# A change to a kernel

A Trainium2 kernel in Tile. Each change is traced through the code before it is run; then its result is given, and at the end why.

## The inputs

From the reference program:

~~~python
D_MODEL = 1024
BATCH = 1
SEQ = 256
DEPTH = 2
GRID_W = 64
CTX_LEN = 256
N_BRANCH = 4
BRANCH_W = D_MODEL // 2
HG_HEADS = 4
HG_DIM = BRANCH_W // HG_HEADS
HG_CHUNK = 64
DA_HEADS = 4
DA_QK_DIM = BRANCH_W // (2 * DA_HEADS)
DA_V_DIM = BRANCH_W // DA_HEADS
Q_BLOCK = 128
ROPE_BASE = 10000.0
ROPE_AXIS_DIM = DA_QK_DIM // 2
CV_WIDTH = 31
SC_WIDTH = 3
MOE_GROUPS = 4
MOE_EXPERTS_PER_GROUP = 8
MOE_EXPERTS = MOE_GROUPS * MOE_EXPERTS_PER_GROUP
MOE_TOP_K = 2
MOE_FF = D_MODEL // 2
MOE_ROW_BLOCK = 128
ADA_CHUNKS = 6
EPS = 1e-6
IN_SPLIT_WIDTHS = (BRANCH_W,) * 8 + (2 * BRANCH_W,) + (BRANCH_W,) * 3 + (D_MODEL,) * N_BRANCH
IN_WIDTH = 13 * BRANCH_W + N_BRANCH * D_MODEL
kernel_name = "hybrid_flow_backbone"
_drawn_inputs = setup_inputs
def setup_inputs(seed: int = 0) -> dict:
    key = jax.random.key(seed)
    ks = jax.random.split(key, 32)
    D, W = D_MODEL, BRANCH_W
    def nrm(i, shape, scale):
        return jax.random.normal(ks[i], shape, jnp.float32) * scale
    return {
        "x": nrm(0, (BATCH, SEQ, D), 1.0),
        "c": nrm(1, (BATCH, D), 1.0),
        "ctx": nrm(2, (BATCH, CTX_LEN, D), 1.0),
        "c_ctx": nrm(3, (D,), 1.0),
        "ada_w": nrm(4, (DEPTH, D, ADA_CHUNKS * D), 0.5 * D ** -0.5),
        "ada_b": nrm(5, (DEPTH, ADA_CHUNKS * D), 0.02),
        "norm1_g": 1.0 + nrm(6, (DEPTH, D), 0.05),
        "norm2_g": 1.0 + nrm(7, (DEPTH, D), 0.05),
        "w_in": nrm(8, (DEPTH, D, IN_WIDTH), D ** -0.5),
        "w_branch": nrm(9, (DEPTH, N_BRANCH, W, D), W ** -0.5),
        "w_out": nrm(10, (DEPTH, D, D), D ** -0.5),
        "hg_lb_logits": nrm(11, (DEPTH, 2, W), 0.5),
        "hg_norm_g": 1.0 + nrm(12, (DEPTH, W), 0.05),
        "da_lambda": nrm(13, (DEPTH, 4, DA_QK_DIM), 0.1),
        "da_norm_g": 1.0 + nrm(14, (DEPTH, DA_V_DIM), 0.05),
        "cv_dw_w": nrm(15, (DEPTH, CV_WIDTH, W), CV_WIDTH ** -0.5),
        "cv_dw_b": nrm(16, (DEPTH, W), 0.02),
        "cv_ln_g": 1.0 + nrm(17, (DEPTH, W), 0.05),
        "cv_ln_b": nrm(18, (DEPTH, W), 0.02),
        "sc_w": nrm(19, (DEPTH, SC_WIDTH, W), SC_WIDTH ** -0.5),
        "moe_w_grp": nrm(20, (DEPTH, D, MOE_GROUPS), D ** -0.5),
        "moe_b_grp": nrm(21, (DEPTH, MOE_GROUPS), 0.01),
        "moe_w_exp": nrm(22, (DEPTH, D, MOE_EXPERTS), D ** -0.5),
        "moe_b_exp": nrm(23, (DEPTH, MOE_EXPERTS), 0.01),
        "moe_w_gate": nrm(24, (DEPTH, MOE_EXPERTS, D, MOE_FF), D ** -0.5),
        "moe_w_up": nrm(25, (DEPTH, MOE_EXPERTS, D, MOE_FF), D ** -0.5),
        "moe_w_down": nrm(26, (DEPTH, MOE_EXPERTS, MOE_FF, D), MOE_FF ** -0.5),
        "final_g": 1.0 + nrm(27, (D,), 0.05),
    }
def setup_inputs(seed=0):
    import zlib
    import numpy as np
    out = dict(_drawn_inputs(seed))
    spreads = {}
    factors = {'hg_norm_g': 7.339,
     'da_lambda': 8.0,
     'da_norm_g': 4.05,
     'cv_dw_b': 5.434,
     'cv_ln_g': 3.886,
     'cv_ln_b': 8.0,
     'moe_b_grp': 46.975,
     'moe_b_exp': 23.147,
     'norm2_g': 2.965}
    for name, (base, spread) in spreads.items():
        noise = np.random.default_rng([zlib.crc32(name.encode()), seed]).standard_normal(out[name].shape)
        drawn = base * np.exp(spread * noise) if base else spread * noise
        out[name] = jnp.asarray(drawn.astype(out[name].dtype))
    for name, factor in factors.items():
        out[name] = (out[name] * factor).astype(out[name].dtype)
    return out
~~~

## The kernel

This version passes the check below. Parts that the changes do not touch are left out, as marked.

~~~python
import math
from contextlib import ExitStack
import numpy as np
import concourse.bass as bass
import concourse.tile as tile
from concourse import mybir
from concourse._compat import with_exitstack
F32 = mybir.dt.float32
F32R = mybir.dt.float32r
I32 = mybir.dt.int32
I8 = mybir.dt.int8
AF = mybir.ActivationFunctionType
ALU = mybir.AluOpType
AX = mybir.AxisListType
P = 128
D = 1024
W = 512
NL = 256
NC_ = 256
NT = NL + NC_
KD = D // P
DEPTH = 2
EPS = 1e-6
GRID_W = 64
FF = 512
NE = 32
TAPS = 31
PAD = 15
BASE = 8
# ... lines 30 to 40 stand in the diff
RING = 4
NORMED = 2
MODUL = 6
LAG = (1, 2)
DAY = ((0, 1), (0, 1))
FIRSTC = (2 * W, 0, W, 3 * W)
SPLITAT = (0, 3, 6)
# ... lines 48 to 54 stand in the diff
PAR = (3, 2)
MAIN = (1, 1)
SIDE = (1.2, 1)
# ... lines 58 to 63 stand in the diff
    cols = []
    for d in range(2):
        t = np.arange(P)[None, :]
        cols.append(((s // BASE == t // BASE) & ((s <= t) if d == 0 else (s >= t))).astype(f))
        for m in LEVELS:
            tc_ = np.arange(64)[None, :]
            p = tc_ // m
            cols.append((s // m == (2 * p if d == 0 else 2 * p + 1)).astype(f))
    masks = np.concatenate(cols, axis=1)
    ident = np.eye(P, dtype=f)
    ustrict = np.triu(np.ones((P, P), f), 1)
    n = np.arange(NL)
    row, col = (n // GRID_W).astype(f), (n % GRID_W).astype(f)
    inv = (f(10000.0) ** (-np.arange(0, 32, 2, dtype=f) / f(32))).astype(f)
    ar, ac = row[:, None] * inv, col[:, None] * inv
    ang = np.concatenate([ar, ar, ac, ac], axis=-1).astype(f)
    cos = np.concatenate([np.cos(ang).T, np.cos(ang).T], axis=0).astype(f)
    sin = np.concatenate([np.sin(ang).T, np.sin(ang).T], axis=0).astype(f)
    rot = np.zeros((P, P), f)
    for b in range(4):
        for j in range(16):
            rot[b * 32 + 16 + j, b * 32 + j] = -1.0
            rot[b * 32 + j, b * 32 + 16 + j] = 1.0
    e = np.arange(NE, dtype=f)
    misc = np.zeros((P, 64), f)
    misc[:, 0:4] = 4 - np.arange(4)
# ... lines 90 to 98 stand in the diff
    sum4 = np.zeros((P, 14), f)
    for v in range(2):
        sum4[v::32, v] = 1.0
# ... lines 102 to 112 stand in the diff
VCOL = {}
_o = 0
for _n, _w in (("norm1_g", 8), ("norm2_g", 8), ("ada_b", 48), ("hg_norm_g", 4), ("da_norm_g", 1), ("cv_dw_b", 4),
               ("cv_ln_g", 4), ("cv_ln_b", 4), ("sc_w", 12), ("cv_dw_w", 4 * TAPS), ("hg_lb_logits", 8)):
# ... lines 117 to 119 left out
def packed(inp):
    def cols(v):
        return v.reshape(-1, P).T
    per = [np.concatenate([cols(inp[n][l]) for n in VCOL], axis=1) for l in range(DEPTH)]
    head = [cols(inp[n]) for n in ("c", "c_ctx", "final_g")]
    vecs = np.concatenate(head + per, axis=1)
    rep = [inp["da_lambda"].reshape(1, -1)]
    for l in range(DEPTH):
        rep += [inp["moe_b_grp"][l][None], inp["moe_b_exp"][l][None]]
    rep = np.broadcast_to(np.concatenate(rep, axis=1), (P, DEPTH * (4 * 64 + 36)))
    wr = np.concatenate([inp["moe_w_grp"], inp["moe_w_exp"]], axis=2).reshape(DEPTH, KD, P, 36).transpose(2, 0, 1, 3)
    xT = np.concatenate([inp["x"][0], inp["ctx"][0]], axis=0).T.reshape(KD, P, NT).transpose(1, 0, 2)
    return {n: np.ascontiguousarray(v) for n, v in (("vecs", vecs), ("rep", rep), ("wr", wr), ("xT", xT))}
class Chunk:
    def __init__(self, src, kt, cols):
        self.src, self.kt, self.cols, self.tile = src, kt, cols, None
class Half:
    def __init__(self, chunk, sel, mm):
        self.chunk, self.sel, self.mm = chunk, sel, mm
        self.pre = self.post = None
class Net:
# ... lines 141 to 145 left out
        self.ex = None
# ... lines 147 to 152 left out
        self.parts = {}
# ... lines 154 to 156 left out
    def name(self, p):
        self.n += 1
        return f"{p}{self.n}"
# ... lines 160 to 168 left out
    def pool(self, st, name, bufs):
        return st.enter_context(self.tc.tile_pool(name=name, bufs=bufs, reuse_waits="tile"))
    def ps(self, tag):
        return self.psum.tile([P, 512], F32, tag=tag, name=self.name(tag), bufs=self.banks[tag])
# ... lines 173 to 176 left out
    def copy(self, out, in_, eng=None):
        if eng is None:
            self.flip ^= 1
            eng = "v" if self.flip else "a"
        if eng == "v":
            self.nc.vector.tensor_copy(out, in_)
        else:
            self.nc.scalar.copy(out, in_)
    def setup(self):
# ... lines 186 to 193 left out
        lo, hi = CO["sum4"]
        nc.scalar.dma_start(cst[:, lo:hi], a["consts"][:, lo:hi])
        self.k = {n: cst[:, lo:hi] for n, (lo, hi) in CO.items() if hi <= nk}
        self.ident = self.k["ident"]
        ones = self.c([P, P], "ones")
        nc.vector.memset(ones, 1.0)
        self.ones = ones
# ... lines 201 to 224 left out
    def load_rest(self):
        nc, a = self.nc, self.a
        nk, ns = CO["masks"][0], CO["sum4"][0]
# ... lines 228 to 238 left out
    def setup_rest(self):
# ... lines 240 to 251 left out
        pr = self.w2([P, DEPTH, 2, 64])
        s2 = self.c([P, DEPTH, 2], "lamx")
        for l in range(DEPTH):
            nc.gpsimd.tensor_tensor(pr[:, l], self.lv[:, l, :, 0, :], self.lv[:, l, :, 1, :], op=ALU.mult)
        nc.vector.tensor_reduce(s2, pr, axis=AX.X, op=ALU.add)
        nc.scalar.activation(s2, s2, AF.Exp)
        for l in range(DEPTH):
            lam = self.c([P, 1], f"lam{l}")
            li = 0.8 - 0.6 * math.exp(-0.3 * l)
            nc.vector.tensor_tensor(lam, s2[:, l, 1:2], s2[:, l, 0:1], op=ALU.subtract)
            nc.vector.tensor_scalar(lam, lam, -li, None, op0=ALU.add)
            self.lam.append((lam, li))
        lg = [self.vec[l]["hg_lb_logits"] for l in range(DEPTH)]
# ... lines 265 to 267 left out
        nc.vector.tensor_tensor(e0[:, 0], lg[0], m, op=ALU.subtract)
        nc.vector.tensor_tensor(e0[:, 1], lg[1], m, op=ALU.subtract)
# ... lines 270 to 273 left out
        nc.vector.tensor_tensor(e0[:, 1], e0[:, 1], m, op=ALU.mult)
        lb = self.c([P, 8], "lb1")
        nc.vector.tensor_tensor(lb, e0[:, 0], e0[:, 1], op=ALU.add)
        nc.vector.tensor_tensor(lb, lb, e0[:, 0], op=ALU.subtract)
# ... lines 278 to 284 stand in the diff
            ring.append(ring.pop(0))
# ... lines 286 to 292 stand in the diff
            self.winc[l, c0] = Chunk(self.a["w_in"][l][:, c0:c0 + 256], KD, 256)
        return self.winc[l, c0]
    def preload(self, l):
        for c0 in FIRSTC[:RING]:
            c = self.win(l, c0)
            c.tile = self.chunk(c.src, c.kt, c.cols)
    def split(self, raw):
        hi = self.sp.tile([P, 4, 256], F32R, tag="hi", name=self.name("hi"))
        lo = self.sp.tile([P, 4, 256], F32R, tag="lo", name=self.name("lo"))
        self.nc.scalar.copy(hi, raw)
        self.nsplit += 1
        eng = self.nc.gpsimd if self.pool_every and self.nsplit % self.pool_every == 0 else self.nc.vector
        eng.tensor_tensor(lo, raw, hi.bitcast(F32), op=ALU.subtract)
        return hi, lo
    def split_act(self, t, n, eng=None):
        hi, lo = self.w2([P, n], F32R), self.w2([P, n], F32R)
        self.nc.scalar.copy(hi, t)
        (eng or self.nc.gpsimd).tensor_tensor(lo, t, hi.bitcast(F32), op=ALU.subtract)
        return hi, lo
    def ada_units(self, l, part, cb):
        nc = self.nc
        c0 = part * D + cb * 512
        st = {}
        def half(kh):
            def mm(raw):
                if kh == 0:
# ... lines 319 to 329 left out
                q = self.ps("aux")
# ... lines 331 to 346 left out
    def ada_group(self, l, part, nb):
# ... lines 348 to 350 left out
        lo = {2: 2, 4: 6}[nb]
        st = {}
        def step(i):
            def mm(raw):
# ... lines 355 to 357 left out
                for b in range(4):
                    kk, u = b // nb, b % nb
                    nc.tensor.matmul(p[32 * b:32 * b + 32, :], self.sT[:, nk * i + kk, :],
                                     raw[:, kk, u * 512:(u + 1) * 512], start=i == 0, stop=i == n - 1,
                                     skip_group_check=True)
# ... lines 363 to 368 left out
                q = self.ps("aux")
# ... lines 370 to 386 left out
    def rstd_of(self, sq, n, width, r=None):
        p = self.ps("aux")
        sq = sq if isinstance(sq, list) else [sq]
# ... lines 390 to 422 left out
    def feat(self, ch, n, sink):
        ps = []
        def half(kh):
            def mm(hi, lo):
# ... lines 427 to 429 left out
                for j in range(2):
                    for k in range(4):
                        kk = kh * 4 + k
                        wh, wl = hi[:, k, j * P:(j + 1) * P], lo[:, k, j * P:(j + 1) * P]
                        nc.tensor.matmul(ps[j], wh, self.hhi[:, kk, 0:n], start=self.first(n, j, kk == 0), stop=False,
                                         skip_group_check=True)
# ... lines 436 to 444 left out
            return [self.ps("mm") for _ in range(2)]
        p = self.ps("mm")
        return [p[:, 0:n], p[:, n:2 * n]]
    def first(self, n, j, start):
        return start and (n == NT or j == 0)
    def tok(self, ch, dst):
        ps = []
        def half(kh):
            def mm(hi, lo):
                nc = self.nc
                if kh == 0:
                    ps.extend(self.ps("mm") for _ in range(2))
# ... lines 457 to 477 left out
        nc.vector.tensor_scalar(dst, src, SIG_MIN, None, op0=ALU.max)
# ... lines 479 to 481 left out
    def hgrn_units(self, l, G, n, alloc=None):
# ... lines 483 to 485 left out
        T = {}
# ... lines 487 to 513 left out
        po = self.ps("aux")
        for d in range(2):
            yield from self.hgrn_dir(l, hd, d, T["f", d, j], T["q", j], T["i", j], po, n)
        sq = self.w2([P, n])
# ... lines 518 to 529 left out
        tt = nc.vector.tensor_tensor
        ptt = nc.gpsimd.tensor_tensor
        key = f
        act(key, f, AF.Exp, scale=-1.0)
        Pt = self.w2()
        act(Pt, key, AF.Ln, bias=self.one)
# ... lines 536 to 547 left out
        Q = self.w2()
# ... lines 549 to 575 left out
        kt = self.w2([P, n])
        act(kt, arg, AF.Exp, scale=-es)
        act(arg, arg, AF.Exp, scale=es)
        ptt(kt, kt, key[:, 0:n], op=ALU.mult)
        tt(arg, arg, q, op=ALU.mult)
# ... lines 581 to 592 left out
        p = self.ps("aux")
# ... lines 594 to 603 left out
            p = self.ps("aux")
# ... lines 605 to 625 left out
        pt = self.ps("aux")
# ... lines 627 to 631 left out
        pS = self.ps("aux")
        for i, c in enumerate(order[:3]):
            nc.tensor.matmul(pS[:, i * P:(i + 1) * P], kT[:, i], itok[:, c, :], start=True, stop=True)
        S = self.w2([P, 3, P])
# ... lines 636 to 650 left out
    def da_units(self, l, G, n):
        win = lambda c: self.win(l, c)
        c0 = 5 * W + G * 256
        T = {}
# ... lines 655 to 671 left out
        cos, sin = self.k["cos"], self.k["sin"]
        for t in (q, k):
            p = self.ps("aux")
            nc.tensor.matmul(p[:, 0:NL], self.k["rot"], t[:, 0:NL], start=True, stop=True)
# ... lines 676 to 679 left out
        for _ in range(DAY[l][0]):
# ... lines 681 to 692 left out
        for _ in range(DAY[l][1]):
# ... lines 694 to 696 left out
        pv = self.ps("aux")
        its = [(seg, qi) for seg in range(n // NL) for qi in range(2)]
        ex, at = {}, {}
# ... lines 700 to 711 left out
                p = self.ps("aux")
# ... lines 713 to 723 left out
                    p = self.ps("aux")
# ... lines 725 to 740 left out
        sq = self.w2([P, n])
# ... lines 742 to 756 left out
    def short_units(self, l, G, n):
        nc = self.nc
        win = lambda c: self.win(l, c)
        ns = n // NL
        c0 = 10 * W + G * 256
        T = {}
# ... lines 763 to 786 left out
    def conformer_units(self, l, G, n):
        nc = self.nc
        win = lambda c: self.win(l, c)
        ns = n // NL
        c0 = 8 * W + G * 256
        T = {}
# ... lines 793 to 814 left out
        p = self.ps("aux")
# ... lines 816 to 883 left out
    def residual(self, dm, p, gate, n, last=False, route=False):
        nc = self.nc
        for v in range(n // NL):
            s = slice(v * NL, (v + 1) * NL)
            x = self.xT[:, dm, s]
            nc.vector.scalar_tensor_tensor(x, p[:, s], gate[:, dm, v:v + 1], x, op0=ALU.mult, op1=ALU.add)
        if last:
            self.square(dm, n)
        if route:
            for v in range(n // NL):
                c = 64 * (dm % 2)
                nc.tensor.matmul(self.lgp[c:c + 64, v * NL:(v + 1) * NL], self.wra[v][:, dm],
                                 self.xT[:, dm, v * NL:(v + 1) * NL], start=dm < 2 and v == 0, stop=dm >= KD - 2,
                                 skip_group_check=True)
# ... lines 898 to 903 left out
        sq = self.acc[i] if dm < 2 else self.w2([P, n]) if self.ex is None else self.scratch(n)
# ... lines 905 to 907 left out
    def out_units(self, l, n):
        nc = self.nc
        gate = self.mod[l][:, 16:24, :]
# ... lines 911 to 937 left out
        hs = [h for cc in range(4) for h in unit(cc)]
        hs[0].pre = reload
# ... lines 940 to 949 left out
        p = self.ps("aux")
# ... lines 951 to 957 left out
        self.lgp = self.ps("aux")
# ... lines 959 to 983 left out
        parts, self.parts = self.parts, {}
# ... lines 985 to 999 left out
    def mixer(self, l):
# ... lines 1001 to 1003 left out
        with ExitStack() as st:
# ... lines 1005 to 1008 left out
            if l:
                def ahead(k):
                    if k in SPLITAT:
                        i = len(self.parts)
                        raw = self.win(l, FIRSTC[i // 2]).tile
# ... lines 1014 to 1035 left out
            def branch(fn, b, G, q, **kw):
                hs, gens = fn(l, G, n, **kw)
# ... lines 1038 to 1043 left out
            slots = iter(range(KD))
# ... lines 1045 to 1050 left out
            for step in ORDER[l].split():
                kind, i = step[0], int(step[1])
# ... lines 1053 to 1060 left out
                else:
                    hs = self.merge_units(l, i, n, merges == 0, merges == 3)
# ... lines 1063 to 1065 left out
                    stream += hs
            if l == 0:
                blocks = [h for g in ((0, 2, 4), (0, 4, 4), (1, 0, 4), (1, 2, 4), (1, 4, 2)) for h in self.ada_group(*g)]
                self.later = self.ada_group(1, 5, 2)
                nb = len(blocks) // 2
                at = ADAAT
                step = (len(stream) - at) / nb
                out = stream[:at]
                for i in range(nb):
                    out += blocks[2 * i:2 * i + 2]
                    out += stream[at + int(i * step):at + int((i + 1) * step)]
                out += stream[at + int(nb * step):]
# ... lines 1078 to 1086 left out
            assert not self.main and not self.side and not any(self.left.values())
    def route(self, l, n, r):
        nc = self.nc
        nt = n // P
# ... lines 1091 to 1105 stand in the diff
        lg = t([P, nt, 36], "lg")
        nv = n // NL
        nc.vector.tensor_tensor(lg.rearrange("p (v i) e -> p v i e", v=nv),
                                p[:, 0:nt * 64].rearrange("p (v i e) -> p v i e", v=nv, e=64)[:, :, :, 0:36],
                                self.brow[:, :, None, :].to_broadcast([P, nv, nt // nv, 36]), op=ALU.add)
        sc = t([P, 8, nt], "sc")
        tt = nc.vector.tensor_tensor
        def bc(x, m):
            return x[:, :, None].to_broadcast([P, nt, m])
        def first_max(src, m, desc, mx, tag):
            nc.vector.tensor_reduce(mx, src, axis=AX.X, op=ALU.max)
            oh = t([P, nt, m], tag)
            tt(oh, src, bc(mx, m), op=ALU.is_equal)
            tt(oh, oh, desc[:, None, :].to_broadcast([P, nt, m]), op=ALU.mult)
            best = t([P, nt], tag + "b")
            nc.vector.tensor_reduce(best, oh, axis=AX.X, op=ALU.max)
            tt(oh, oh, bc(best, m), op=ALU.is_equal)
            return oh
        gl = lg[:, :, 0:4]
        goh = first_max(gl, 4, gi, sc[:, 0], "goh")
        ge = t([P, nt, 4], "ge")
        tt(ge, gl, bc(sc[:, 0], 4), op=ALU.subtract)
        nc.scalar.activation(ge, ge, AF.Exp)
        nc.vector.tensor_reduce(sc[:, 1], ge, axis=AX.X, op=ALU.add)
# ... lines 1130 to 1133 left out
        sel = t([P, nt, 8], "sel")
# ... lines 1135 to 1137 left out
        oh2 = first_max(sel, 8, ei, sc[:, 3], "oh2")
        tt(sc[:, 4], sc[:, 3], sc[:, 2], op=ALU.subtract)
# ... lines 1140 to 1142 left out
        tt(sc[:, 5], sc[:, 5], sc[:, 1], op=ALU.mult)
        tt(sc[:, 6], sc[:, 5], sc[:, 4], op=ALU.mult)
        O = []
        for i, oh in enumerate((oh1, oh2)):
            o = t([P, nt, 4, 8], f"O{i}")
            tt(o, oh[:, :, None, :].to_broadcast([P, nt, 4, 8]), goh[:, :, :, None].to_broadcast([P, nt, 4, 8]),
               op=ALU.mult)
            O.append(o.rearrange("p i g e -> p i (g e)"))
        Os = t([P, nt, NE], "Os", F32R)
        tt(Os, O[0], O[1], op=ALU.add)
        for i in range(nt):
            tt(cum[:, i + 1], cum[:, i], Os[:, i], op=ALU.add)
        p = self.ps("aux")
# ... lines 1156 to 1158 left out
        nc.tensor.matmul(p[:, nt * NE:(nt + 1) * NE], self.onesr, cum[:, nt], start=True, stop=True, skip_group_check=True)
        cnt = p[:, nt * NE:(nt + 1) * NE]
        stt = nc.vector.scalar_tensor_tensor
        rank = t([P, nt, NE], "rank", pool=R)
        over = t([P, nt, NE], "over", pool=R)
# ... lines 1164 to 1196 stand in the diff
        for i in range(2):
            s = t([P, nt], f"s{i}", pool=R)
            tt(tmp, O[i], slot, op=ALU.mult)
            nc.vector.tensor_reduce(s, tmp, axis=AX.X, op=ALU.add)
            s12.append(s)
# ... lines 1202 to 1225 stand in the diff
        nc.vector.tensor_copy(tot, totf)
        w12 = []
        for i in range(2):
            w = t([P, nt], f"w{i}", pool=R)
            nc.vector.tensor_copy(w, sc[:, 5 + i])
            w12.append(w)
        return dict(s=s12, w=w12, tab=tab, tot=tot, blocks=blocks, rank=rank, over=over, cap=cap, O=Ob)
    def spread(self, n, R, which=("s", "w")):
        nc = self.nc
        for src in which:
            for i in range(2):
                p = self.ps("aux")
                for j in range(n // P):
                    nc.tensor.matmul(p[:, j * P:(j + 1) * P], R[src][i][:, j:j + 1].to_broadcast([P, P]), self.ident,
                                     start=True, stop=True)
# ... lines 1241 to 1253 stand in the diff
        for i in range(nt):
            tmp = ex.tile([P, 4 * CAP], F32, tag="gtmp", name=self.name("gtmp"), bufs=EXB[self.l][1])
            nc.vector.tensor_scalar(tmp[:, 0:ns], iota, sm[:, 0, i:i + 1], None, op0=ALU.is_equal)
            nc.vector.scalar_tensor_tensor(gm[:, i, 0:ns], iota, sm[:, 1, i:i + 1], tmp[:, 0:ns], op0=ALU.is_equal,
                                           op1=ALU.add)
        xs = ex.tile([P, KD, 4 * CAP], F32, tag="xs", name=self.name("xs"), bufs=EXB[self.l][4])
        for k in range(KD):
            p = self.ps("aux")
            for i in range(nt):
                for part, hh in enumerate(self.hk):
                    nc.tensor.matmul(p[:, 0:ns], hh[:, i, k * P:(k + 1) * P], gm[:, i, 0:ns],
# ... lines 1265 to 1296 stand in the diff
        gs = ex.tile([P, n], F32R, tag="gs", name=self.name("gs"), bufs=2)
        scr = self.scratch(n)
        for i in range(2):
            nc.vector.scalar_tensor_tensor(scr, R["s", i], sid[:, 0:1], R["w", i], op0=ALU.is_equal, op1=ALU.mult,
                                           accum_out=sid[:, 1 + i:2 + i])
# ... lines 1302 to 1326 stand in the diff
        nc, tc = self.nc, self.tc
        gate = self.mod[l][:, 40:48, :]
        a = self.a
        with ExitStack() as st:
# ... lines 1331 to 1336 stand in the diff
                hk = [flat(self.big16(F32R, "hk")) for i in range(2)]
            else:
                b = flat(self.big16(F32R, "hk"))
# ... lines 1340 to 1343 left out
            self.hk = [h.rearrange("p (i d) -> p i d", d=D) for h in hk]
            with ExitStack() as st2:
                h2p, mw = self.pool(st2, f"h2p{l}", 1), self.pool(st2, f"mw{l}", 4)
                self.work = mw
                r = self.rstd_of(self.acc[::-1], n, D)
# ... lines 1349 to 1352 left out
                R = self.route(l, n, r)
                h2 = h2p.tile([P, KD, n], F32, tag="h2", name=f"h2_{l}")
                A, B = self.A2[l], self.mod[l][:, 24:32, :]
                for k in range(KD):
                    x, o = self.xT[:, k, 0:n], h2[:, k]
                    (nc.gpsimd if k % 2 else nc.vector).tensor_tensor(o, x, r, op=ALU.mult)
                    for v in range(n // NL):
                        c = slice(v * NL, (v + 1) * NL)
                        nc.scalar.activation(o[:, c], o[:, c], AF.Identity, bias=B[:, k, v:v + 1], scale=A[:, k, v:v + 1])
                for i in range(nt):
                    for q in range(2):
                        p = self.ps("mm")
                        for k in range(4):
# ... lines 1366 to 1377 stand in the diff
            def expert(at):
                r = nc.values_load(at, engines=(mybir.EngineType.SP,), min_val=0, max_val=NE - 1,
# ... lines 1380 to 1394 stand in the diff
            self.rings = [r2]
# ... lines 1396 to 1417 stand in the diff
        base = self.rt.tile([P, 1], F32, tag="base", name=f"base{l}")
        cur = self.rt.tile([P, NENT], I32, tag="cur", name=f"cur{l}")
        t = lambda shape, tag, dt=F32: ex.tile(shape, dt, tag=tag, name=self.name(tag), bufs=1)
        tt, stt = nc.vector.tensor_tensor, nc.vector.scalar_tensor_tensor
        with tc.If(total > 0):
            pc = self.ps("aux")
            q = self.ps("aux")
            cc = t([NE, 3], "o_cc")
            nc.tensor.matmul(pc[0:NE, 0:1], R["blocks"], self.ident[:, 0:1], start=True, stop=True)
            nc.vector.tensor_copy(cc[:, 0:1], pc[0:NE, 0:1])
            nc.tensor.matmul(pc[0:NE, 8:9], us, cc[:, 0:1], start=True, stop=True)
            nc.tensor.matmul(q[:, 0:NE], cc[:, 0:1].to_broadcast([NE, P]), us, start=True, stop=True)
# ... lines 1430 to 1436 stand in the diff
                             stop=True)
            nc.vector.tensor_copy(cur, q[:, 64:64 + NENT])
            sh = t([P, NE], "o_sh")
# ... lines 1440 to 1446 stand in the diff
                nc.vector.tensor_copy(of, R["O"][i])
                tt(of, of, slot, op=ALU.mult)
# ... lines 1449 to 1459 stand in the diff
                nc.vector.tensor_copy(cur[:, 0:NENT - 2], nxt[:, 2:NENT])
            for dm in range(KD):
                self.square(dm, n, again=True)
            self.tables(self.acc[0][:, 0:1])
            self.rstd_of(self.acc[::-1], n, D, self.acc[0])
    def finish(self):
        nc = self.nc
        with self.tc.tile_pool(name="fin", bufs=2) as w:
# ... lines 1468 to 1480 left out
    def tables(self, after):
        d = self.norm.tile([P, 1], F32, tag="dummy", name=self.name("dummy"))
        self.nc.scalar.copy(d, after)
        self.tc.keep_in_program_order(self.nc.scalar.preload_act_table_set(TABLES))
    def run(self, upto=99):
# ... lines 1486 to 1488 left out
        with ExitStack() as c2:
# ... lines 1490 to 1494 left out
            first = [h for cb in range(2) for part in range(2) for h in self.ada_units(0, part, cb)]
# ... lines 1496 to 1513 left out
_INS = ["ada_w", "w_in", "w_branch", "w_out", "moe_w_gate", "moe_w_up", "moe_w_down"]
_OUTS = [((P, KD, NL), "float32")]
def kernel(**inputs):
# ... lines 1517 to 1522 left out
    given = {n: np.ascontiguousarray(inputs[n]) for n in _INS}
# ... lines 1524 to 1528 left out
    shape, dtype = _OUTS[0]
# ... lines 1530 to 1535 left out
~~~

## The check

Each version is built for the chip and then run in the instruction-level simulator with its race detector on. The run must end, and the outputs must be finite and agree with the reference within bounds. A version can fail by a data race, a semaphore race, a deadlock, NaN or inf, wrong values, a read of memory that it has not written, or a refusal by the build. The simulator fills memory that was never written with NaN and refuses most reads of bytes that still belong to an earlier tile. Tile gives a tile its slot at its first write; tiles of one tag take their slots in the order in which the code first writes them, while other ready work may be reordered; a deadlock over slots is found when the kernel is built.

## Change 1, to the kernel above

~~~diff
--- before.py
+++ after.py
@@ -30,11 +30,11 @@
 LEVELS = (8, 16, 32, 64)
 NM = P + 64 * len(LEVELS)
 CAP = 64
-HEAVY = (2, 0)
-FIRST = 2
-HPLACE = (8, 20)
+GROUPS = ("SQMHQMMHQMMQM", "SSQQMQQMQQ")
+SHARE = {"S": 2, "H": 1, "M": 2, "Q": 4}
 NOWHERE = 8192.0
-NENT = 16
+NENT = 32
+NSLOT = 256 + 3 * NE
 TABLES = "natural_log_exp_and_others"
 LF_MIN = -20.0
 SIG_MIN = -87.0
@@ -48,7 +48,7 @@
 ADAAT = 20
 SHIFT = 0
 RING2 = (7, 8)
-EXB = ((3, 2, 2, 4, 1), (3, 2, 2, 4, 1))
+EXB = ((3, 2, 2, 1, 1), (3, 2, 2, 1, 1))
 W2BUFS = (32, 12)
 ORDER = ("h0 c0 c1 h1 s0 s1 m3 d0 d1 m0 m2 m1", "h0 c0 c1 h1 s0 s1 m3 d0 d1 m0 m1 m2")
 W1BUFS = (0, 24)
@@ -58,6 +58,19 @@
 AHEAD = (3, 4)
 PSUM = ((3, 5),)
 POOL_LO = (0, 0)
+def plan(l):
+    todo, groups, r = GROUPS[l], [None] * len(GROUPS[l]), 0
+    base, cap = [0] * NE, [0] * NE
+    for kind in "SHMQ":
+        m = SHARE[kind]
+        for i, g in enumerate(todo):
+            if g == kind:
+                groups[i] = list(range(r, r + m))
+                for j in range(m):
+                    base[r + j], cap[r + j] = P * i + P // m * j, P // m
+                r += m
+    assert r == NE
+    return groups, base, cap
 def constants():
     f = np.float32
     s = np.arange(P)[:, None]
@@ -90,9 +103,14 @@
     misc[:, 4:12] = 8 - np.arange(8)
     misc[:, 12:44] = e
     misc[:, 44] = np.arange(P)
-    misc[:, 45:52] = 64.0 * np.arange(1, 8)
-    misc[:, 52:60] = np.arange(8)
-    iota = np.broadcast_to(np.arange(256, dtype=f), (P, 256))
+    misc[:, 45:53] = 64.0 * np.arange(8)
+    slots = []
+    for l in range(DEPTH):
+        t = np.zeros((P, NSLOT), f)
+        t[:, 0:256] = np.arange(256)
+        _, t[:, 256:256 + NE], t[:, 256 + NE:256 + 2 * NE] = plan(l)
+        t[:, 256 + 2 * NE:] = -e + 1e5 * (8 - e) * (e < 2 * GROUPS[l].count("S"))
+        slots.append(t)
     sel = np.zeros((P, 36), f)
     for e_ in range(36):
         sel[e_, e_] = sel[64 + e_, e_] = 1.0
@@ -102,11 +120,11 @@
         for b in range(4):
             sum4[32 * b + v, 2 + 2 * (b % 2) + v] = 1.0
             sum4[32 * b + v, 6 + 2 * b + v] = 1.0
-    return np.ascontiguousarray(np.concatenate([ident, ustrict, rot, cos, sin, misc, iota, sel, sum4, masks], axis=1))
+    return np.ascontiguousarray(np.concatenate([ident, ustrict, rot, cos, sin, misc, sel, sum4, masks] + slots, axis=1))
 CO = {}
 _o = 0
 for _n, _w in (("ident", P), ("ustrict", P), ("rot", P), ("cos", NL), ("sin", NL), ("misc", 64),
-               ("iota", 256), ("sel", 36), ("sum4", 14), ("masks", 2 * NM)):
+               ("sel", 36), ("sum4", 14), ("masks", 2 * NM), ("slots0", NSLOT), ("slots1", NSLOT)):
     CO[_n] = (_o, _o + _w)
     _o += _w
 NCONST = _o
@@ -278,7 +296,7 @@
         omlb = self.c([P, 8], "omlb1")
         nc.vector.tensor_scalar(omlb, lb, -1.0, 1.0, op0=ALU.mult, op1=ALU.add)
         self.lb = [None, (lb, omlb)]
-    def chunk(self, src, kt, cols):
+    def chunk(self, src, kt, cols, rows="(k p) c -> p k c"):
         ring = self.rings[self.nchunk % len(self.rings)]
         self.nchunk += 1
         if isinstance(ring, list):
@@ -286,7 +304,7 @@
             t = ring[-1].rearrange("p (k c) -> p k c", k=kt)
         else:
             t = ring.tile([P, kt, cols], F32, tag="raw", name=self.name("raw"))
-        self.nc.sync.dma_start(t, src.rearrange("(k p) c -> p k c", p=P))
+        self.nc.sync.dma_start(t, src.rearrange(rows, p=P))
         return t
     def win(self, l, c0):
         if (l, c0) not in self.winc:
@@ -1091,15 +1109,12 @@
         R = self.rt
         t = lambda shape, tag, dt=F32, pool=None: (pool or self.work).tile(shape, dt, tag=tag, name=f"{tag}_{l}", bufs=1)
         k = self.k["misc"]
-        gi, ei, ee, b64 = k[:, 0:4], k[:, 4:12], k[:, 12:44], k[:, 45:52]
+        gi, ei, b64 = k[:, 0:4], k[:, 4:12], k[:, 45:53]
+        baser, capr, first = (self.slots[:, 256 + i * NE:256 + (i + 1) * NE] for i in range(3))
         lt = t([P, n], "lt")
         nc.vector.tensor_tensor(lt, self.lgp[:, 0:n], r, op=ALU.mult)
         cum = t([P, nt + 1, NE], "cum", F32R)
         nc.gpsimd.memset(cum[:, 0].bitcast(F32), 0.0)
-        H = HEAVY[l]
-        if H:
-            hot = t([P, H, NE], "hot")
-            nc.gpsimd.memset(hot, 0.0)
         p = self.ps("aux")
         for i in range(nt):
             nc.tensor.matmul(p[:, i * 64:i * 64 + 36], lt[:, i * P:(i + 1) * P], self.k["sel"], start=True, stop=True)
@@ -1164,33 +1179,27 @@
         slot = t([P, nt, NE], "slot")
         cap = t([P, NE], "cap", pool=R)
         nc.scalar.copy(rank, p[:, 0:nt * NE].rearrange("p (i e) -> p i e", e=NE))
-        if H:
-            key = t([P, NE - FIRST], "key")
-            hs = t([P, 8], "hs")
-            w = t([P, 5, NE], "w")
-            stt(key, cnt[:, FIRST:], float(NE), ee[:, FIRST:], op0=ALU.mult, op1=ALU.subtract)
-            for i in range(H):
-                nc.vector.tensor_reduce(hs[:, i:i + 1], key, axis=AX.X, op=ALU.max)
-                nc.vector.tensor_scalar(hot[:, i, FIRST:], key, hs[:, i:i + 1], None, op0=ALU.is_equal)
-                if i == 0:
-                    stt(key, hot[:, 0, FIRST:], -1e6, key, op0=ALU.mult, op1=ALU.add)
-                stt(w[:, 4], hot[:, i], 1.0, ee, op0=ALU.mult, op1=ALU.mult, accum_out=hs[:, 2 + i:3 + i])
-            tt(w[:, 0], hot[:, 0], hot[:, 1], op=ALU.add)
-            stt(w[:, 1], ee, hs[:, 2:3], ee, op0=ALU.is_gt, op1=ALU.subtract)
-            stt(w[:, 1], ee, hs[:, 3:4], w[:, 1], op0=ALU.is_gt, op1=ALU.add)
-            stt(w[:, 1], w[:, 0], -1.0, w[:, 1], op0=ALU.add, op1=ALU.mult)
-            nc.vector.tensor_scalar(w[:, 3], w[:, 1], 0.5, None, op0=ALU.mult)
-            for i in range(H):
-                stt(w[:, 3], w[:, 1], float(HPLACE[i]), w[:, 3], op0=ALU.is_ge, op1=ALU.add)
-            for i in range(H):
-                stt(w[:, 3], hot[:, i], HPLACE[i] / 2.0 + i, w[:, 3], op0=ALU.mult, op1=ALU.add)
-            nc.vector.tensor_scalar(cap, w[:, 0], float(CAP), float(CAP), op0=ALU.mult, op1=ALU.add)
-            block, unit = w[:, 3], 2.0 * CAP
-        else:
-            nc.vector.memset(cap, float(CAP))
-            block, unit = ee, float(CAP)
-        tt(over, rank, cap[:, None, :].to_broadcast([P, nt, NE]), op=ALU.is_ge)
-        stt(slot, block[:, None, :].to_broadcast([P, nt, NE]), unit, rank, op0=ALU.mult, op1=ALU.add)
+        key = t([P, NE], "key")
+        col = t([NE, 4], "col")
+        oh = t([NE, NE], "oh")
+        sq = t([NE, NE], "sq")
+        stt(key, cnt, float(NE), first, op0=ALU.mult, op1=ALU.add)
+        stt(sq, key[0:NE], 1.0, self.ident[0:NE, 0:NE], op0=ALU.mult, op1=ALU.mult, accum_out=col[:, 0:1])
+        stt(sq, key[0:NE], col[:, 0:1], self.ones[0:NE, 0:NE], op0=ALU.is_gt, op1=ALU.mult, accum_out=col[:, 1:2])
+        nc.vector.tensor_scalar(oh, self.slots[0:NE, 0:NE], col[:, 1:2], None, op0=ALU.is_equal)
+        for i, x in enumerate((baser, capr)):
+            stt(sq, oh, 1.0, x[0:NE], op0=ALU.mult, op1=ALU.mult, accum_out=col[:, 2 + i:3 + i])
+        q = self.ps("aux")
+        nc.tensor.matmul(q[:, 2 * NE:3 * NE], k[0:NE, 44:45].to_broadcast([NE, P]), oh, start=True, stop=True,
+                         skip_group_check=True)
+        for i in range(2):
+            nc.tensor.matmul(q[:, i * NE:(i + 1) * NE], col[:, 2 + i:3 + i].to_broadcast([NE, P]), self.ident[0:NE, 0:NE],
+                             start=True, stop=True, skip_group_check=True)
+        tab = t([P, NE], "tab", I32, pool=R)
+        nc.vector.tensor_copy(tab, q[:, 2 * NE:3 * NE])
+        nc.scalar.copy(cap, q[:, NE:2 * NE])
+        tt(over, rank, q[:, None, NE:2 * NE].to_broadcast([P, nt, NE]), op=ALU.is_ge)
+        tt(slot, rank, q[:, None, 0:NE].to_broadcast([P, nt, NE]), op=ALU.add)
         stt(slot, over, NOWHERE, slot, op0=ALU.mult, op1=ALU.add)
         s12, Ob = [], []
         tmp = t([P, nt, NE], "tmp")
@@ -1202,24 +1211,13 @@
             o = t([P, nt, NE], f"Ob{i}", I8, pool=R)
             nc.gpsimd.tensor_copy(o, O[i])
             Ob.append(o)
-        tab = None
-        if H:
-            tab = t([P, NE], "tab", I32, pool=R)
-            tt(hs[:, 4:5], hs[:, 2:3], hs[:, 3:4], op=ALU.min)
-            tt(hs[:, 5:6], hs[:, 2:3], hs[:, 3:4], op=ALU.max)
-            nc.vector.tensor_scalar(hs[:, 5:6], hs[:, 5:6], -1.0, None, op0=ALU.add)
-            stt(w[:, 2], ee, hs[:, 4:5], ee, op0=ALU.is_ge, op1=ALU.add)
-            stt(w[:, 2], ee, hs[:, 5:6], w[:, 2], op0=ALU.is_ge, op1=ALU.add)
-            nc.vector.tensor_copy(w[:, 2, NE - H:], hs[:, 2:2 + H])
-            nc.vector.tensor_copy(tab, w[:, 2])
-        nb = n // CAP - 1
+        nb = n // CAP
         cmp = t([P, NE, nb], "cmp")
+        rest = t([P, NE], "rest")
         blocks = t([P, NE], "blocks", pool=R)
-        tt(cmp, cnt[:, :, None].to_broadcast([P, NE, nb]), b64[:, None, 0:nb].to_broadcast([P, NE, nb]), op=ALU.is_gt)
+        tt(rest, cnt, cap, op=ALU.subtract)
+        tt(cmp, rest[:, :, None].to_broadcast([P, NE, nb]), b64[:, None, 0:nb].to_broadcast([P, NE, nb]), op=ALU.is_gt)
         nc.vector.tensor_reduce(blocks, cmp, axis=AX.X, op=ALU.add)
-        if H:
-            tt(blocks, blocks, w[:, 0], op=ALU.subtract)
-            nc.vector.tensor_scalar(blocks, blocks, 0.0, None, op0=ALU.max)
         totf = t([P, 1], "totf")
         tot = t([P, 1], "tot", I32, pool=R)
         nc.vector.tensor_reduce(totf, blocks, axis=AX.X, op=ALU.add)
@@ -1241,13 +1239,12 @@
                 if (src, i) not in R:
                     R[src, i] = self.rt.tile([P, n], F32, tag=f"{src}b{i}", name=self.name(f"{src}b{i}_"))
                 nc.scalar.copy(R[src, i], p[:, 0:n])
-    def gather(self, l, n, R, sid0, ne):
+    def gather(self, l, n, R, sid0, ns):
         nc = self.nc
         nt = n // P
         ex = self.ex
-        ns = ne * CAP
         gm = ex.tile([P, nt, 4 * CAP], F32R, tag="gm", name=self.name("gm"), bufs=1)
-        iota = self.k["iota"][:, 0:ns]
+        iota = self.slots[:, 0:ns]
         sm = ex.tile([P, 2, nt], F32, tag="sm", name=self.name("sm"))
         for i in range(2):
             nc.vector.tensor_scalar(sm[:, i], R["s"][i], sid0, None, op0=ALU.subtract)
@@ -1265,32 +1262,29 @@
                                      start=i == 0 and part == 0, stop=i == nt - 1 and part == 1)
             self.copy(xs[:, k, 0:ns], p[:, 0:ns])
         return xs
-    def up(self, wg, wu, xs, es):
-        nc, ex = self.nc, self.ex
-        ps = [self.ps("mm") for _ in es]
+    def up(self, ws, xs):
+        nc = self.nc
+        p = self.ps("mm")
+        c = P // len(ws)
         for kh in range(2):
-            g, u = (self.chunk(w[kh * 512:(kh + 1) * 512, :], 4, FF) for w in (wg, wu))
+            raw = [self.chunk(w[kh * 512:(kh + 1) * 512, :], 4, FF, "(p k) c -> p k c") for w in ws]
             for k in range(4):
                 kk = kh * 4 + k
-                for e, p in zip(es, ps):
-                    x = xs[:, kk, e * CAP:(e + 1) * CAP]
-                    nc.tensor.matmul(p[0:64], x, g[:, k, :], start=kk == 0, stop=kk == 7, skip_group_check=True)
-                    nc.tensor.matmul(p[64:128], x, u[:, k, :], start=kk == 0, stop=kk == 7, skip_group_check=True)
-        hTs = []
-        for p in ps:
-            h = ex.tile([P, FF], F32, tag="h", name=self.name("h"))
-            nc.scalar.activation(h[64:128], p[0:64], AF.Silu)
-            nc.vector.tensor_tensor(h[64:128], h[64:128], p[64:128], op=ALU.mult)
-            q = self.ps("aux")
-            for k in range(4):
-                nc.tensor.transpose(q[:, k * CAP:(k + 1) * CAP], h[64:128, k * P:(k + 1) * P], self.ident[64:128, 64:128])
-            hT = ex.tile([P, 4, CAP], F32, tag="hT", name=self.name("hT"), bufs=EXB[self.l][3])
-            self.copy(hT, q[:, 0:4 * CAP].rearrange("p (k s) -> p k s", s=CAP))
-            hTs.append(hT)
-        return hTs
+                for i, r in enumerate(raw):
+                    s = slice(i * c, (i + 1) * c)
+                    nc.tensor.matmul(p[s], xs[:, kk, s], r[:, k, :], start=kk == 0, stop=kk == 7, skip_group_check=True)
+        return p
+    def turned(self, h):
+        nc, ex = self.nc, self.ex
+        q = self.ps("aux")
+        for k in range(4):
+            nc.tensor.transpose(q[:, k * P:(k + 1) * P], h[:, k * P:(k + 1) * P], self.ident)
+        hT = ex.tile([P, 4, P], F32, tag="hT", name=self.name("hT"), bufs=EXB[self.l][3])
+        self.copy(hT, q.rearrange("p (k s) -> p k s", s=P))
+        return hT
     def scratch(self, n):
         return self.ex.tile([P, n], F32, tag="scr", name=self.name("scr"), bufs=EXB[self.l][2])
-    def down(self, wds, hTs, R, n, sid0, gate, last):
+    def places(self, R, n, sid0):
         nc, ex = self.nc, self.ex
         sid = ex.tile([P, 4], F32, tag="sid", name=self.name("sid"), bufs=4)
         nc.vector.tensor_scalar(sid[:, 0:1], self.k["misc"][:, 44:45], sid0, None, op0=ALU.add)
@@ -1302,25 +1296,35 @@
         nc.vector.tensor_tensor(sid[:, 3:4], sid[:, 1:2], sid[:, 2:3], op=ALU.add)
         nc.vector.tensor_scalar(scr, R["s", 0], sid[:, 0:1], None, op0=ALU.is_equal)
         nc.vector.scalar_tensor_tensor(gs, R["s", 1], sid[:, 0:1], scr, op0=ALU.is_equal, op1=ALU.add)
+        return sid, gs
+    def down(self, ws, hT, sid):
+        nc, ex = self.nc, self.ex
+        ps = [self.ps("mm") for _ in range(2)]
+        c = P // len(ws)
+        for r in range(2):
+            raw = [self.chunk(w[r * 256:(r + 1) * 256, :], 2, D, "(p k) c -> p k c") for w in ws]
+            for k in range(2):
+                for j, p in enumerate(ps):
+                    for i, w in enumerate(raw):
+                        s = slice(i * c, (i + 1) * c)
+                        nc.tensor.matmul(p[s], hT[:, 2 * r + k, s], w[:, k, j * 512:(j + 1) * 512],
+                                         start=r == 0 and k == 0, stop=r == 1 and k == 1, skip_group_check=True)
         parts = []
-        for c in range(2):
-            raw = [self.chunk(w[:, c * 512:(c + 1) * 512], 4, 512) for w in wds]
-            p = self.ps("mm")
-            for k in range(4):
-                for i in range(2):
-                    nc.tensor.matmul(p[64 * i:64 * i + 64], hTs[i][:, k, :], raw[i % len(raw)][:, k, :], start=k == 0,
-                                     stop=k == 3, skip_group_check=True)
+        for p in ps:
             yh = ex.tile([P, 512], F32R, tag="yh", name=self.name("yh"), bufs=EXB[self.l][0])
             yl = ex.tile([P, 512], F32R, tag="yl", name=self.name("yl"), bufs=EXB[self.l][0])
             nc.scalar.activation(yh, p, AF.Copy, scale=sid[:, 3:4])
             nc.vector.scalar_tensor_tensor(yl, p, sid[:, 3:4], yh.bitcast(F32), op0=ALU.mult, op1=ALU.subtract)
             parts.append((yh, yl))
-        for c, (yh, yl) in enumerate(parts):
-            for j in range(4):
-                p = self.ps("aux")
-                nc.tensor.matmul(p[:, 0:n], yh[:, j * P:(j + 1) * P], gs, start=True, stop=False)
-                nc.tensor.matmul(p[:, 0:n], yl[:, j * P:(j + 1) * P], gs, start=False, stop=True)
-                self.residual(4 * c + j, p, gate, n, last)
+        return parts
+    def add(self, c, part, gs, n, gate, last):
+        nc = self.nc
+        yh, yl = part
+        for j in range(4):
+            p = self.ps("aux")
+            nc.tensor.matmul(p[:, 0:n], yh[:, j * P:(j + 1) * P], gs, start=True, stop=False)
+            nc.tensor.matmul(p[:, 0:n], yl[:, j * P:(j + 1) * P], gs, start=False, stop=True)
+            self.residual(4 * c + j, p, gate, n, last)
     def moe(self, l):
         n = NT if l == 0 else NL
         nt = n // P
@@ -1331,6 +1335,8 @@
             r1, r2 = self.ring1, self.pool(st, f"ring2{l}", RING2[l])
             self.rings = [r for i in range(max(RING, RING2[l])) for r in [r1] * (i < RING) + [r2] * (i < RING2[l])]
             self.rt = self.pool(st, f"rt{l}", 1)
+            self.slots = self.rt.tile([P, NSLOT], F32, tag="slots", name=f"slots{l}")
+            nc.sync.dma_start(self.slots, a["consts"][:, slice(*CO[f"slots{l}"])])
             flat = lambda t: t.rearrange("p k t -> p (k t)")
             half = KD * NT // 2
             if l == 0:
@@ -1366,12 +1372,14 @@
                             nc.tensor.transpose(p[:, k * P:(k + 1) * P], h2[:, 4 * q + k, i * P:(i + 1) * P], self.ident)
                         o = self.hk[0][:, i, q * 512:(q + 1) * 512]
                         lo = self.hk[1][:, i, q * 512:(q + 1) * 512]
-                        nc.scalar.copy(o, p)
+                        by4 = lambda t: t.rearrange("t (k f) -> t k f", k=4)
+                        pv = p.rearrange("t (f k) -> t k f", k=4)
+                        nc.scalar.copy(by4(o), pv)
                         if q:
-                            nc.vector.tensor_tensor(lo, p, o.bitcast(F32), op=ALU.subtract)
+                            nc.vector.tensor_tensor(by4(lo), pv, by4(o).bitcast(F32), op=ALU.subtract)
                         else:
                             h = self.w2()
-                            nc.scalar.copy(h, p)
+                            nc.scalar.copy(by4(h), pv)
                             nc.gpsimd.tensor_tensor(lo, h, o.bitcast(F32), op=ALU.subtract)
             self.ex = self.pool(st, f"ex{l}", 2)
             wsrc = lambda E: [a[nm][l, E] for nm in ("moe_w_gate", "moe_w_up", "moe_w_down")]
@@ -1380,15 +1388,14 @@
                                    skip_runtime_bounds_check_because="an expert's index")
                 return [a[nm][l, bass.ds(r, 1)].rearrange("o a b -> (o a) b")
                         for nm in ("moe_w_gate", "moe_w_up", "moe_w_down")]
-            H = HEAVY[l]
-            pairs = [(p, p + 1) for p in range(0, NE - H, 2)]
-            for i in range(H):
-                pairs.insert(HPLACE[i] // 2 + i, (NE - H + i,))
-            for i, pr in enumerate(pairs):
+            self.due = []
+            groups = plan(l)[0]
+            given = 2 * GROUPS[l].count("S")
+            for i, ranks in enumerate(groups):
                 if i % 2 == 0:
-                    xs = self.gather(l, n, R, float(2 * i * CAP), min(4, 2 * (len(pairs) - i)))
-                ws = [wsrc(p) if H == 0 or p < FIRST else expert(R["tab"][0:1, p:p + 1]) for p in pr]
-                self.pair(ws, xs, 2 * (i % 2), R, float(2 * i * CAP), gate, n, i + 1 == len(pairs))
+                    xs = self.gather(l, n, R, float(i * P), min(2, len(groups) - i) * P)
+                ws = [wsrc(r) if r < given else expert(R["tab"][0:1, r:r + 1]) for r in ranks]
+                self.group(ws, xs[:, :, i % 2 * P:(i % 2 + 1) * P], R, float(i * P), gate, n, i + 1 == len(groups))
             if l + 1 < DEPTH:
                 self.rings = [r1]
                 self.preload(l + 1)
@@ -1396,22 +1403,37 @@
             self.overflow(l, n, R, gate, expert)
             self.ex = None
             self.rings = [self.ring1]
-    def pair(self, ws, xs, at, R, sid0, gate, n, last=False):
-        if len(ws) == 2:
-            hTs = [self.up(w[0], w[1], xs, [at + i])[0] for i, w in enumerate(ws)]
-        else:
-            hTs = self.up(ws[0][0], ws[0][1], xs, [at, at + 1])
+    def group(self, ws, xs, R, sid0, gate, n, last=False, now=False):
+        nc = self.nc
+        h = self.ex.tile([P, FF], F32, tag="h", name=self.name("h"))
+        src = lambda t: t.rearrange("s (r f k) -> s r k f", r=2, k=2)
+        o = h.rearrange("s (r k f) -> s r k f", r=2, k=2)
+        p = self.up([w[0] for w in ws], xs)
+        nc.scalar.activation(o, src(p), AF.Silu)
+        self.pay()
+        p = self.up([w[1] for w in ws], xs)
+        nc.vector.tensor_tensor(o, o, src(p), op=ALU.mult)
+        self.pay()
+        hT = self.turned(h)
         if last:
-            self.tables(hTs[-1][:, 0, 0:1])
+            self.tables(hT[:, 0, 0:1])
         if ("s", 0) not in R:
             self.spread(n, R)
-        self.down([w[2] for w in ws], hTs, R, n, sid0, gate, last)
+        sid, gs = self.places(R, n, sid0)
+        parts = self.down([w[2] for w in ws], hT, sid)
+        self.due = [(c, part, gs, n, gate, last) for c, part in enumerate(parts)]
+        if last or now:
+            self.pay()
+            self.pay()
         if last:
             self.rstd_of(self.acc[::-1], n, D, self.acc[0])
+    def pay(self):
+        if self.due:
+            self.add(*self.due.pop(0))
     def overflow(self, l, n, R, gate, expert):
         nc, tc, ex = self.nc, self.tc, self.ex
         nt = n // P
-        nblk = NE + HEAVY[l]
+        slots = float(P * len(GROUPS[l]))
         us = self.k["ustrict"][0:NE, 0:NE]
         total = nc.values_load(R["tot"][0:1, 0:1], min_val=0, max_val=NENT - 1,
                                skip_runtime_bounds_check_because="a count of blocks")
@@ -1430,7 +1452,7 @@
             nc.vector.tensor_copy(cc[:, 1:2], pc[0:NE, 8:9])
             tt(cc[:, 2:3], cc[:, 1:2], cc[:, 0:1], op=ALU.add)
             ent = t([NE, 2, NENT], "o_ent")
-            io = self.k["iota"][0:NE, 0:NENT]
+            io = self.slots[0:NE, 0:NENT]
             nc.vector.tensor_scalar(ent[:, 0], io, cc[:, 1:2], None, op0=ALU.is_ge)
             stt(ent[:, 1], io, cc[:, 2:3], ent[:, 0], op0=ALU.is_lt, op1=ALU.mult)
             nc.tensor.matmul(q[:, 64:64 + NENT], self.k["misc"][0:NE, 44:45].to_broadcast([NE, P]), ent[:, 1], start=True,
@@ -1440,7 +1462,7 @@
             slot = t([P, nt, NE], "o_slot")
             of = t([P, nt, NE], "o_of")
             stt(sh, q[:, 0:NE], float(CAP), R["cap"], op0=ALU.mult, op1=ALU.subtract)
-            nc.vector.tensor_scalar(sh, sh, float(nblk * CAP) - NOWHERE, None, op0=ALU.add)
+            nc.vector.tensor_scalar(sh, sh, slots - NOWHERE, None, op0=ALU.add)
             tt(slot, R["rank"], sh[:, None, :].to_broadcast([P, nt, NE]), op=ALU.add)
             tt(slot, slot, R["over"], op=ALU.mult)
             for i in range(2):
@@ -1449,11 +1471,11 @@
                 nc.vector.tensor_reduce(R["s"][i], of, axis=AX.X, op=ALU.add)
                 nc.vector.tensor_scalar(R["s"][i], R["s"][i], NOWHERE, None, op0=ALU.add)
             self.spread(n, R, ("s",))
-            nc.vector.memset(base, float(nblk * CAP))
+            nc.vector.memset(base, slots)
             with tc.For_i(0, total, 2):
-                xs = self.gather(l, n, R, base, 2)
+                xs = self.gather(l, n, R, base, P)
                 ws = [expert(cur[0:1, j:j + 1]) for j in range(2)]
-                self.pair(ws, xs, 0, R, base, gate, n)
+                self.group(ws, xs, R, base, gate, n, now=True)
                 nc.vector.tensor_scalar(base, base, 2.0 * CAP, None, op0=ALU.add)
                 nxt = t([P, NENT], "o_nxt", I32)
                 nc.vector.tensor_copy(nxt, cur)
~~~

### Trace

1. Hunks in order.
- Constants: `HEAVY`, `FIRST`, `HPLACE` give way to `GROUPS`, `SHARE`; `NENT` 32; `NSLOT` = 352.
- `EXB[l][3]` (tag `hT`): bufs 4 to 1.
- `plan`: groups, base and cap per rank.
- `constants`, `CO`: `b64` = 64·(0..7); `iota` leaves the resident constants; `slots0/1` follow `masks`.
- `chunk`: a `rows` argument.
- `route`: rank-based `key`, `col`, `oh`, `sq`; new `aux` tile `q`; `tab`, `cap`, `over`, `slot`; `blocks` from `rest`.
- `gather`: `ns` passed in; iota from `self.slots`.
- `up`, `turned`, `places`, `down`, `add`: 128 slots shared by 1, 2 or 4 experts; "(p k)" weight rows; tags `mm`, `aux`, `h`, `hT`, `yh`, `yl`, `gs`, rings.
- `moe`: `slots` DMA; permuted copies into `hk`; group loop.
- `group`, `pay`: scatter deferred by one group.
- `overflow`: `slots`, `io`, `now=True`.

2. Does `plan` reach 32? Layer 0 "SQMHQMMHQMMQM": S 1·2, H 2·1, M 6·2, Q 4·4 = 32, 13 groups. Layer 1: S 2·2, M 2·2, Q 6·4 = 32, 10 groups. The `t[:, 256:...] = plan(l)` assignment broadcasts 32-long lists over rows.

3. Who writes `self.slots`? The DMA at the head of `moe`, before `route`, `gather`, `overflow`. The `cst` loads use `nk = CO["masks"][0]` and `sum4` from `CO`, so they follow the new offsets. The body of `load_rest` is left out.

4. Ranking. `key = 32·cnt + first`, with `first = -e + 1e5·(8-e)` for e < given. Keys are distinct and below 2^24; 32·cnt ≤ 16384 < 1e5, so expert e < given gets rank e, agreeing with `wsrc(r) if r < given`. `col[:,0]` is the diagonal, since `cnt` is replicated by `onesr`. `col[:,1]` counts larger keys, the rank. `oh[e,r]` = (r == rank e); `col[:,2:4]` = base and cap of the expert. `q[:,64:96]` = Σ_e e·oh[e,r], the expert of rank r. `q[:,0:64]` broadcasts base and cap. The three matmuls are each start and stop on disjoint columns. The Trainium skill, "PSUM — Partial Sum Buffer", states that a first matmul clears bits and not data, so all three results stay. Each VectorE instruction has one PSUM input at most (`cnt` or `q`); SBUF inputs start at partition 0.

5. Blocks. `rest = cnt - cap`; the count of j with `rest > 64j` is ceil(rest/64). Layer 0: nb = 8, `b64` has 8 columns; layer 1: nb = 4. Can the total exceed 31? Layer 0 has 1024 assignments: Σ rest/64 < 16 plus one per overflowing expert. Capacity is 1664 slots assigned by load, so 32 blocks would need overflow spread over nearly all experts, which 1024 assignments against those caps cannot give. `q[:, 64:96]` fits. Overflow slot = rank − cap + 64·prefix + `slots`; `group` with two experts has c = 64, matching.

6. Layout of `up`. Copy: `hk` position q·512 + k·128 + f takes `p` column 4f + k, feature q·512 + 4f + k. In `gather`, chunk kk = 4q + k, partition f is that feature. Weight chunk kh with "(p k)": `r[p,k]` is row kh·512 + 4p + k. They agree, e.g. kk = 5, p = 3: 512+12+1 = 525 on both sides.

7. Layout of `down`. `h` position r·256 + k·128 + f takes `p` column r·256 + 2f + k. `hT[f, 2r+k]` is that feature; `w[f,k]` is row r·256 + 2f + k. Chunk [P,2,1024] is 8 KiB per partition, as [P,4,512] was. The views have three free dims, with one PSUM input. Consistent.

8. PSUM groups for Q: outputs `p[0:32]`, `p[32:64]`, `p[64:96]`, `p[96:128]`, each with its own start. The same page gives the zero region as bank × written quadrants, so the four groups do not clear each other; all use the same full row tile. `ada_group` already writes `p[32*b:32*b+32]` for b = 0..3, including 96. In `down`, `ps[0]`, `ps[1]` are separate banks.

9. Ring slots. As first set, `self.rings` interleaves r1 (4) and r2 (7 or 8): 11 or 12 entries. A Q group holds 4 chunks at once, two of each ring at most three of r2; kh = 1 takes 4 more as kh = 0 drains. Each chunk is consumed in the order issued, before 11 further chunks. If r1 is a list, reuse of an entry comes 11 chunks later, after its matmuls are traced. In `overflow`, `rings = [r2]`, two at once against 7: enough, and the preloaded r1 tiles are untouched.

10. `mm` slots, with `PSUM = ((3, 5),)`. Per group: up-gate p1, up p2, down ps0, ps1. p1 is released by Silu, p2 by the multiply, both before `down` writes. At most 3 are live. `aux` tiles in `add`, `turned`, `gather` are read at once. In `route`, `lgp`, two `p` and `q` make 4.

11. Do deferred tiles deadlock? `yh` bufs 3: group g takes slots 0,1; group g+1 takes 2 and 0, after both `pay()` calls traced the readers of g. Those readers need only g's `down`. `gs` bufs 2: gs(g) is read during g+1's `up`, gs(g+1) written after; gs(g+2) needs add(g), long traced. `hT` bufs 1: hT(g+1) waits on down(g), earlier in TensorE order and independent of it. `xs` bufs 1: gather at i = 2 waits on up(1); the pending add(1) does not read `xs`. `sid` is read only in `down`. No cycle.

12. Order of pays. Group 0: `due` is empty, both pays do nothing. Group 1 pays c = 0, 1 of group 0, then overwrites an empty list. Last group (12 or 9): pays the previous with `last` False, then its own two with `last` True, so squares follow all residual updates. With 13 groups, i = 12 gathers min(2,1)·128 = 128 slots and reads `xs[:, :, 0:128]`, all written. `due` is empty on entering `tc.If`, and `now=True` empties it inside the loop body.

13. Empty slots. `gm` columns are zero, so `xs`, `h` and the output are zero; `sid[:,3]` is 0. `h` is written on all 128 partitions before `turned`. For odd `total`, `cur` beyond it is 0, a valid expert with no tokens. `sid0` is a float or the pointer `base`, both as before.

14. Space. `slots` adds 1408 bytes in `rt`; `iota` removal frees 1 KiB; `hT` goes from 4×1 KiB to 1×2 KiB; `cmp` grows 128 bytes; `o_ent`, `cur`, `o_nxt` grow under 300 bytes together. Before `ex` opens the net is about +0.5 KiB; the total cannot be formed from the printed lines.

15. Registers. `values_load` calls on SP in the group loop: layer 0 has 30 as before; layer 1 now has 28 where it had none. Up to four are in use per group rather than two. The Trainium skill does not say how many registers SP has, so this stays a possible refusal only.

16. Weighing. No certain fault appears. The riskiest new accesses are the permuted reads `pv` and `src(p)` against "(p k)" weight rows, closed by `p.rearrange("t (f k) -> t k f", k=4)` and `"s (r f k) -> s r k f"` in steps 6 and 7, and the deferred `add`, closed by the two `self.pay()` calls ahead of `down`. Residual risk is a build refusal over space or registers. The forecast is a pass.

Verdict before the run: it passes the check (chance of passing: 77 in 100).

### Result

The version passed the check. It also gave the right result on a Trainium2 chip.

## Why change 1 passed

A near version was refused by the build:

~~~text
ValueError: Not enough space for pool "ex0" with 43.71875 kb per partition, max_allocated=0 in MemoryType.SB. There was 43.28125 kb per partition left
  Pool allocated at kernel.py:188
  line 1554, in kernel: kernel_body(tc, args, out)
~~~

From that version to this one:

~~~diff
--- before.py
+++ after.py
@@ -49,5 +49,5 @@
 SHIFT = 0
 RING2 = (7, 8)
-EXB = ((3, 2, 2, 2, 1), (3, 2, 2, 2, 1))
+EXB = ((3, 2, 2, 1, 1), (3, 2, 2, 1, 1))
 W2BUFS = (32, 12)
 ORDER = ("h0 c0 c1 h1 s0 s1 m3 d0 d1 m0 m2 m1", "h0 c0 c1 h1 s0 s1 m3 d0 d1 m0 m1 m2")
@@ -110,5 +110,5 @@
         t[:, 0:256] = np.arange(256)
         _, t[:, 256:256 + NE], t[:, 256 + NE:256 + 2 * NE] = plan(l)
-        t[:, 256 + 2 * NE:] = -e + 1e5 * (e < 2 * GROUPS[l].count("S"))
+        t[:, 256 + 2 * NE:] = -e + 1e5 * (8 - e) * (e < 2 * GROUPS[l].count("S"))
         slots.append(t)
     sel = np.zeros((P, 36), f)
~~~

The near version fails on SBUF room for pool `ex0`. The rule comes from the message: the build refuses a pool larger than what is left per partition.

`turned` widens `hT` from [P, 4, CAP] (1 KiB) to `[P, 4, P]` (2 KiB), with `bufs=EXB[self.l][3]`. The near version has `EXB = ((3, 2, 2, 2, 1), ...)`, so two slots and 4 KiB. It needed 43.71875 kb against 43.28125 left, 448 bytes short. The other line that differs, the `(8 - e)` factor in the ranking constants, changes values only and no tile size.

This version has `(3, 2, 2, 1, 1)`. The layer 0 sum in KiB is `gm` 4, `gtmp` 2, `xs` 8, `h` 4, `hT` 2, `scr` 4, `gs` 4, `yh` 6 and `yl` 6, which makes 40. The tiles `sm`, `sid` and the `o_` tiles add 1760 bytes if each is rounded up to 32 bytes. The total is 41.71875, exactly 2 below the message's figure, and leaves 1.5625 KiB.

One slot does not deadlock. For its slot, the next `self.copy(hT, ...)` waits only for the previous group's `down` matmuls (and `tables` in the last group, which has no successor in that loop). Those are traced earlier and need nothing from the next group. The deferred `add` reads `yh`, `yl` and `gs`, not `hT`.

The trace in hindsight. Steps 6, 7 and 11 decided it; space stayed a residual doubt.
- Step 9, "at most three of r2": the list ends in four r2 entries (layer 0) or five (layer 1), so a Q group can hold four, still under 7.
- Step 11, "`sid` is read only in `down`": `places` reads it too; harmless.
- Step 11, "Those readers need only g's `down`": the matmuls in `add` also read `gs` from g's `places`, which is traced before `down`; harmless.
- Step 14, "the total cannot be formed": `ex0` sums to 41.71875 KiB; only the room left is unprinted.

Step 10 guessed that `mm` has 3 banks. Steps 3 and 9 rested on left-out lines. The build settles the space and SP register doubts.

To carry over. When a change widens a tile in a pool that opens late, multiply the new tile size by its `bufs` and sum the pool against what is left per partition. If `bufs` drops to 1 to pay for the width, check that the readers of the old tile need neither the next write nor anything that waits for it.
